# A change to a kernel

A Trainium2 kernel in Tile. Each change is traced through the code before it is run; then its result is given, and at the end why.

## The inputs

From the reference program:

~~~python
D_MODEL = 1024
BATCH = 1
SEQ = 1024
DEPTH = 1
N_BRANCH = 4
MIX_WIDTH = D_MODEL // 4
S5_GROUP_CH = 16
S5_GROUPS = MIX_WIDTH // S5_GROUP_CH
S5_STATE = 64
SGU_CHUNK = 128
SGU_GROUPS = MIX_WIDTH // 64
DN_HEAD_DIM = 64
DN_HEADS = MIX_WIDTH // DN_HEAD_DIM
DN_CONV = 4
DN_CHUNK = 64
DIFF_V_DIM = 64
DIFF_HEADS = MIX_WIDTH // DIFF_V_DIM
DIFF_QK_DIM = DIFF_V_DIM // 2
ATTN_BLOCK = 128
D_FF = 2816
FFN_CONV = 3
EPS = 1e-6
IN_SIZES = (
    MIX_WIDTH,
    2 * MIX_WIDTH,
    3 * MIX_WIDTH,
    MIX_WIDTH,
    DN_HEADS,
    DN_HEADS,
    MIX_WIDTH,
    MIX_WIDTH,
    MIX_WIDTH,
    N_BRANCH * D_MODEL,
)
N_IN = sum(IN_SIZES)
IN_SPLITS = tuple(int(s) for s in np.cumsum(IN_SIZES)[:-1])
kernel_name = 'hybrid_parallel_gated_block'
_first_inputs = setup_inputs
_narrow_inputs = setup_inputs
~~~

The reference program's inputs, by name, type and shape:

~~~text
x: float32 [1, 1024, 1024]
norm_mix_g: float32 [1, 1024]
w_in: float32 [1, 1024, 6664]
s5_lam_re: float32 [1, 16, 64]
s5_lam_im: float32 [1, 16, 64]
s5_log_step: float32 [1, 16]
s5_b_re: float32 [1, 16, 64, 16]
s5_b_im: float32 [1, 16, 64, 16]
s5_c_re: float32 [1, 16, 16, 64]
s5_c_im: float32 [1, 16, 16, 64]
s5_d: float32 [1, 256]
s5_w_glu: float32 [1, 256, 256]
s5_b_glu: float32 [1, 256]
sgu_norm_g: float32 [1, 256]
sgu_w_s: float32 [1, 4, 128, 128]
sgu_b_s: float32 [1, 4, 128]
dn_conv_w: float32 [1, 4, 768]
dn_a_log: float32 [1, 4]
dn_dt_bias: float32 [1, 4]
dn_norm_g: float32 [1, 64]
diff_lq1: float32 [1, 32]
diff_lk1: float32 [1, 32]
diff_lq2: float32 [1, 32]
diff_lk2: float32 [1, 32]
diff_norm_g: float32 [1, 64]
w_br_s5: float32 [1, 256, 1024]
w_br_sgu: float32 [1, 256, 1024]
w_br_dn: float32 [1, 256, 1024]
w_br_diff: float32 [1, 256, 1024]
w_out: float32 [1, 1024, 1024]
norm_ffn_g: float32 [1, 1024]
ffn_w_up: float32 [1, 1024, 5632]
ffn_conv_w: float32 [1, 3, 5632]
ffn_conv_b: float32 [1, 5632]
ffn_w_down: float32 [1, 2816, 1024]
norm_final_g: float32 [1024]
~~~

## The kernel

This version passes the check below. Parts that the changes do not touch are left out, as marked.

~~~python
import itertools
import math
from contextlib import ExitStack
import numpy as np
import concourse.bass as bass
import concourse.tile as tile
from concourse import mybir
from concourse._compat import with_exitstack
F32 = mybir.dt.float32
F32R = mybir.dt.float32r
BF16 = mybir.dt.bfloat16
I32 = mybir.dt.int32
AF = mybir.ActivationFunctionType
ALU = mybir.AluOpType
AX = mybir.AxisListType
PSUM = bass.MemoryType.PSUM
DRAM = bass.MemoryType.DRAM
P = 128
L = 1024
NK = 8
EPS = 1e-6
NEG = -1.0e30
GELU_C = math.sqrt(2.0 / math.pi)
LAM_INIT = 0.8 - 0.6 * math.exp(-0.3 * 0)
N_FF = 22
S5_G = 16
S5_NG = 2
SLOPES = [2.0 ** (-8.0 * (h + 1) / 4) for h in range(4)]
B_S5, B_SGU, B_DN, B_Z, B_DQ, B_DK, B_DV, B_GATE = 0, 2, 6, 12, 14, 16, 18, 20
# ... lines 30 to 35 left out
    same = row // 64 == col // 64
# ... lines 37 to 51 left out
def alibi_rows():
    t = np.arange(L)
    k = np.zeros((9, L), np.float32)
    k[0] = t % 128
    q = np.zeros((4, 9, L), np.float32)
    for j in range(8):
        k[1 + j] = t // 128 == j
        for h in range(4):
            q[h, 1 + j] = -SLOPES[h] * 128.0 * (t // 128 - j)
    for h in range(4):
        q[h, 0] = SLOPES[h]
    return k, q
class Products:
    def __init__(self, nc):
        self.nc, self.now = nc, 0.0
    def matmul(self, out, w, x, **kw):
        n = 1
        for d in x.shape[1:]:
            n *= d
        self.now += max(n, 64) * (4 if x.dtype == F32 else 1) / 2400.0
        return self.nc.tensor.matmul(out, w, x, **kw)
    def transpose(self, out, x, ident):
        self.now += 2 * x.shape[0] / 2400.0
        return self.nc.tensor.transpose(out, x, ident)
class Builder:
    def __init__(self, ctx, tc, a, out):
        self.ctx, self.tc, self.nc, self.a, self.out = ctx, tc, tc.nc, a, out
        self.n = 0
        self.pe = Products(tc.nc)
        self.early, self.started = {}, {}
    def pool(self, stack, name, bufs=1, space=None, side=None):
        kw = {} if space is None else {"space": space}
        if side is not None:
            kw["side"] = side
        return stack.enter_context(self.tc.tile_pool(name=name, bufs=bufs, **kw))
    def weave(self, *tasks):
        pe = self.pe
        ready = {g: pe.now for g in tasks}
        while ready:
# ... lines 91 to 95 left out
            wait = next(g, None)
            if wait is None:
                del ready[g]
            else:
                ready[g] = pe.now + wait
    def t(self, pool, shape, dt=F32, tag=None, bufs=None):
        self.n += 1
        kw = {} if bufs is None else {"bufs": bufs}
        return pool.tile(list(shape), dt, tag=tag, name=f"{tag}_{self.n}", **kw)
    def psums(self, stack, name, **bufs):
        self.pp = self.pool(stack, name, space=PSUM)
        self.pb = bufs
    def ps(self, tag="ps"):
        if tag not in self.pb:
            tag = "ps"
        return self.t(self.pp, [P, L if tag == "p2" else 512], F32, tag, self.pb[tag])
    def copy_to(self, eng, out, in_):
        if eng is self.nc.scalar:
            eng.copy(out, in_)
        else:
            eng.tensor_copy(out, in_)
    def split(self, hi, lo, src, e_hi=None, e_lo=None):
        self.copy_to(e_hi or self.nc.scalar, hi, src)
        (e_lo or self.nc.vector).tensor_tensor(lo, src, hi.bitcast(F32), op=ALU.subtract)
    def load_block(self, src, e_hi=None, e_lo=None, n=8, tag="w", step=8, bufs=(2, 2)):
        raw = self.t(self.wp, [P, 8, 128], F32, tag + "raw", bufs[0])
        self.nc.sync.dma_start(raw[:, :n, :], src)
        out = []
        for k0 in range(0, n, step):
            m = min(step, n - k0)
            hi = self.t(self.wp, [P, step, 128], F32R, tag + "hi", bufs[1])
            lo = self.t(self.wp, [P, step, 128], F32R, tag + "lo", bufs[1])
            self.split(hi[:, :m, :], lo[:, :m, :], raw[:, k0:k0 + m, :], e_hi, e_lo)
            out += [(hi[:, k, :], lo[:, k, :]) for k in range(m)]
        return out
    def mm3_steps(self, out, pairs):
        n, last = 0, 3 * len(pairs) - 1
        for wh, wl, xh, xl in pairs:
            for w, x in ((wh, xh), (wl, xh), (wh, xl)):
                self.pe.matmul(out, w, x, start=n == 0, stop=n == last)
                n += 1
            yield 0.0
    def mm3(self, out, pairs):
        for _ in self.mm3_steps(out, pairs):
            pass
    def dense_steps(self, w, x, evac, ps=None, first=()):
        for f in range(2):
            s = slice(512 * f, 512 * f + 512)
            if f < len(first):
                o = first[f]
            else:
                o = ps() if ps else self.ps("pd")
                yield from self.mm3_steps(o, [(wh, wl, x[0][:, k, s], x[1][:, k, s]) for k, (wh, wl) in enumerate(w)])
            evac(s, o)
    def dense(self, w, x, evac):
        for _ in self.dense_steps(w, x, evac):
            pass
    def products(self, w, s, o):
        self.mm3(o, [(wh, wl, self.h_hi[:, k, s], self.h_lo[:, k, s]) for k, (wh, wl) in enumerate(w)])
        return o
    def load_in(self, blk):
        if blk not in self.early:
            tag, bufs = ("g", (1, 2)) if blk >= B_GATE else ("w", (1, 3))
            e_lo = self.nc.gpsimd if blk >= B_GATE else self.nc.vector
            self.early[blk] = self.load_block(self.a["w_in"][blk], e_lo=e_lo, tag=tag, step=4, bufs=bufs)
        return self.early[blk]
    def gate_ps(self):
        return self.t(self.pg, [P, 512], F32, "pg", 2)
    def project(self, blk, evac):
        w = self.load_in(blk)
        ps = self.gate_ps if blk >= B_GATE else None
        yield from self.dense_steps(w, (self.h_hi, self.h_lo), evac, ps, self.started.pop(blk, ()))
    def scaled(self, out, ps, s, sc=None):
        r = self.rt[:ps.shape[0], s]
        if sc is None:
            self.nc.vector.tensor_tensor(out, ps, r, op=ALU.mult)
        else:
            self.nc.vector.scalar_tensor_tensor(out, ps, sc, r, op0=ALU.mult, op1=ALU.mult)
    def rsqrt(self, pool, v, shape, tag):
        e = self.nc.vector
        y = self.t(pool, shape, F32, tag + "y")
        a = self.t(pool, shape, F32, tag + "a")
        e.tensor_scalar(a.bitcast(I32), v.bitcast(I32), 1, None, op0=ALU.logical_shift_right)
        e.tensor_scalar(y.bitcast(I32), a.bitcast(I32), -1.0, float(0x5F3759DF), op0=ALU.mult, op1=ALU.add)
        for _ in range(3):
            e.tensor_tensor(a, y, y, op=ALU.mult)
            e.scalar_tensor_tensor(a, a, -0.5, v, op0=ALU.mult, op1=ALU.mult)
            e.scalar_tensor_tensor(y, a, 1.5, y, op0=ALU.add, op1=ALU.mult)
        return y
    def exp_small(self, pool, x, shape, tag):
        nc = self.nc
        ms = 12582912.0
        xc, n, r, q, e = (self.t(pool, shape, F32, tag + s) for s in "xnrqe")
        nc.vector.tensor_scalar(xc, x, -87.0, 88.0, op0=ALU.max, op1=ALU.min)
        nc.vector.tensor_scalar(n, xc, 1.4426950408889634, ms, op0=ALU.mult, op1=ALU.add)
# ... lines 191 to 198 left out
        return e
    def sincos_small(self, pool, th, shape, tag):
        nc = self.nc
        ms = 12582912.0
        k, r, r2, s, c, m, am, t1, t2 = (self.t(pool, shape, F32, tag + x) for x in "krwscmabd")
        v = nc.vector
        v.tensor_scalar(k, th, 2.0 / math.pi, ms, op0=ALU.mult, op1=ALU.add)
# ... lines 206 to 232 left out
    def scale_split(self, x, g, hi, lo, e_hi):
        if e_hi is self.nc.scalar:
            e_hi.activation(hi, x, AF.Copy, scale=g)
        else:
            e_hi.tensor_scalar(hi, x, g, None, op0=ALU.mult)
        self.nc.vector.scalar_tensor_tensor(lo, x, g, hi.bitcast(F32), op0=ALU.mult, op1=ALU.subtract)
    def add_square(self, pool, x, ssq, k, e_add):
        nc = self.nc
        sq = ssq if k == 0 else self.t(pool, ssq.shape, F32, "rms_sq", 2)
        nc.scalar.activation(sq, x, AF.Square)
        if k:
            e_add.tensor_tensor(ssq, ssq, sq, op=ALU.add)
    def rms_scale(self, pool, sq, ones, sc, tag="rs"):
        nc = self.nc
        chunks = [sq[:, k, :] for k in range(sq.shape[1])] if len(sq.shape) == 3 else [sq]
        n, g = sq.shape[-1] // P, ones.shape[1]
        ps = self.ps()
        for i in range(n):
            for k, x in enumerate(chunks):
                self.pe.matmul(ps[:, g * i:g * i + g], x[:, P * i:P * i + P], ones, start=k == 0, stop=k == len(chunks) - 1)
        m = self.t(pool, [P, n * g], F32, tag + "m", 1)
        nc.vector.tensor_scalar(m, ps[:, 0:n * g], sc, EPS, op0=ALU.mult, op1=ALU.add)
        return self.rsqrt(pool, m, [P, n * g], tag)
    def rms_rows(self, r, g=1):
        out = []
        for i in range(r.shape[1] // g):
            if i % 4 == 0:
                out.append(self.ps())
            for j in range(g):
                rows = slice(P // g * j, P // g * (j + 1))
                self.pe.matmul(out[-1][rows, P * (i % 4):P * (i % 4) + P], r[:, g * i + j:g * i + j + 1].to_broadcast([P, P // g]),
                                      self.ident, start=True, stop=True)
        return out
    def setup(self):
        nc, tc, ctx = self.nc, self.tc, self.ctx
        self.cp = self.pool(ctx, "const", side="left")
        self.dp = self.pool(ctx, "dram", space=DRAM)
        self.c = self.t(self.cp, [P, C_END], F32, "consts")
        self.ident = self.c[:, C_ID:C_ID + 128]
        self.ones = self.t(self.cp, [P, 1], F32, "ones")
        nc.vector.memset(self.ones, 1.0)
        nc.scalar.activation(self.t(self.cp, [P, 1], F32, "warm"), self.ones, AF.Square)
        self.cols = self.t(self.cp, [P, self.a["cols"].shape[1]], F32, "cols")
        self.rt = self.t(self.cp, [P, L], F32, "rt")
    def col(self, name, n=None):
        o, w = COLS[name]
        return self.cols[:, o:o + w]
    def norm_in(self):
        nc = self.nc
        with ExitStack() as st:
            xp = self.pool(st, "xin", side="right")
            xs = []
            for f in range(2):
                s = slice(512 * f, 512 * f + 512)
                x = self.t(xp, [P, NK, 512], F32, "x", 2)
                for k in range(0, NK, 2):
                    nc.sync.dma_start(x[:, k:k + 2, :], self.a["xT"][:, k:k + 2, s])
                xs.append(x)
                if f == 0:
                    nc.scalar.dma_start(self.cols, self.a["cols"])
                    raw = self.t(xp, [P, 8, 8], F32, "abraw")
                    nc.scalar.dma_start(raw, self.a["w_ab"])
                    nc.scalar.dma_start(self.c, self.a["consts"])
                    self.load_in(B_DN)
                    self.load_in(B_GATE)
            self.w_ab = self.t(self.cp, [P, 8, 40], F32R, "wab")
            nc.gpsimd.memset(self.w_ab.bitcast(F32), 0.0)
            nc.vector.tensor_copy(self.w_ab[:, :, 0:8], raw)
            nc.vector.tensor_tensor(self.w_ab[:, :, 32:40], raw, self.w_ab[:, :, 0:8].bitcast(F32), op=ALU.subtract)
            g = self.col("norm_mix_g")
            self.started = {"ab": [], B_DN: [], B_GATE: []}
            r = []
            for f in range(2):
                s = slice(512 * f, 512 * f + 512)
                for k in range(NK):
                    self.scale_split(xs[f][:, k, :], g[:, k:k + 1], self.h_hi[:, k, s], self.h_lo[:, k, s], nc.vector)
                self.started["ab"].append(self.ab_products(s))
                if f:
                    self.spread_scale(r[0], 0)
                self.started[B_DN].append(self.products(self.early[B_DN], s, self.ps("pd")))
                self.started[B_GATE].append(self.products(self.early[B_GATE], s, self.gate_ps()))
                ssq = self.t(xp, [P, 512], F32, "ssq", 2)
                for k in range(NK):
                    x = xs[f][:, k, :]
                    sq = ssq if k == 0 else self.t(xp, [P, 512], F32, "rms_sq", 4)
                    nc.scalar.activation(sq, x, AF.Square)
                    if k:
                        nc.vector.tensor_tensor(ssq, ssq, sq, op=ALU.add)
                r.append(self.rms_scale(xp, ssq, self.ones, 1.0 / 1024, f"rs{f}"))
            self.spread_scale(r[1], 1)
    def spread_scale(self, r, f):
        self.nc.scalar.copy(self.rt[:, 512 * f:512 * f + 512], self.rms_rows(r)[0])
    def ab_products(self, s):
        ps = self.ps()[0:40, :]
        for k in range(NK):
            self.pe.matmul(ps, self.w_ab[:, k, :], self.h_hi[:, k, s], start=k == 0, stop=False)
            self.pe.matmul(ps, self.w_ab[:, k, :], self.h_lo[:, k, s], start=False, stop=k == NK - 1)
        return ps
    def dn_scalars(self, keep, pool):
        nc = self.nc
        self.d = self.t(keep, [P, D_END], F32, "dnc")
        nc.sync.dma_start(self.d, self.a["dn_consts"])
        self.sel = self.t(keep, [32, 384], F32R, "sel")
        nc.vector.tensor_copy(self.sel, self.d[0:32, D_SEL:D_SEL + 384])
        ab = self.t(pool, [40, L], F32, "ab")
        for f in range(2):
            s = slice(512 * f, 512 * f + 512)
            self.scaled(ab[:, s], self.started["ab"][f], s)
        yield LAT["ab"]
        tk = self.t(pool, [P, 8, 40], F32, "abt")
        for f in range(2):
            pt = self.ps()
            for i in range(4):
                m = 4 * f + i
                self.pe.transpose(pt[:, 40 * i:40 * i + 40], ab[:, 128 * m:128 * m + 128], self.ident[0:40, 0:40])
            nc.vector.tensor_copy(tk[:, 4 * f:4 * f + 4, :], pt[:, 0:160].rearrange("p (m c) -> p m c", c=40))
        S = [P, 8, 4]
        cp = keep
        av = self.t(pool, [P, 8, 8], F32, "abv")
        nc.vector.tensor_tensor(av, tk[:, :, 0:8], tk[:, :, 32:40], op=ALU.add)
        beta = self.t(cp, S, F32, "beta")
        nc.scalar.activation(beta, av[:, :, 4:8], AF.Tanh, scale=0.5)
        nc.vector.tensor_scalar(beta, beta, 0.5, 0.5, op0=ALU.mult, op1=ALU.add)
        x = self.t(pool, S, F32, "spx")
        na = self.t(pool, S, F32, "spn")
        nc.vector.tensor_tensor(x, av[:, :, 0:4], self.col("dt_bias").unsqueeze(1).to_broadcast(S), op=ALU.add)
        nc.vector.tensor_scalar(na, x, -1.0, None, op0=ALU.mult)
# ... lines 360 to 382 left out
        G = self.t(cp, [P, 2, 8, 4], F32, "G")
# ... lines 384 to 390 left out
    def conv(self, c, t, s, halo, w, b=None):
        nc = self.nc
        n = halo.shape[1]
        if b is None:
            nc.scalar.activation(c[:, s], t, AF.Copy, scale=w[:, n:n + 1])
        else:
            nc.scalar.activation(c[:, s], t, AF.Identity, scale=w[:, n:n + 1], bias=b)
        for d in range(1, n + 1):
            wd = w[:, n - d:n - d + 1]
            o = c[:, s.start + d:s.stop]
            nc.vector.scalar_tensor_tensor(o, t[:, :512 - d], wd, o, op0=ALU.mult, op1=ALU.add)
            if s.start:
                o = c[:, s.start:s.start + d]
                nc.vector.scalar_tensor_tensor(o, halo[:, n - d:n], wd, o, op0=ALU.mult, op1=ALU.add)
        if s.start == 0:
            nc.vector.tensor_copy(halo, t[:, 512 - n:512])
    def dn_conv(self, pool, blk, tag):
        nc = self.nc
        cw = self.col("dn_conv_w")[:, 4 * blk:4 * blk + 4]
        c = self.t(pool, [P, L], F32, tag)
        halo = self.t(pool, [P, 3], F32, "halo", 2)
        def evac(s, ps):
            t = self.t(pool, [P, 512], F32, "silt", 1)
            self.scaled(t, ps, s)
            self.conv(c, t, s, halo, cw)
            nc.scalar.activation(t, c[:, s], AF.Tanh, scale=0.5)
            nc.vector.scalar_tensor_tensor(c[:, s], t, 1.0, c[:, s], op0=ALU.add, op1=ALU.mult)
        yield from self.project(B_DN + blk, evac)
        return c
    def dn_convs(self, pool, pr):
        self.qkv = []
        for b, tag in ((pr, "sq"), (2 + pr, "sk"), (4 + pr, "sv")):
            self.qkv.append((yield from self.dn_conv(pool, b, tag)))
    def delta_net(self, pool):
        for pr in range(2):
            yield from self.dn_pair(pool, pr, self.qkv)
    def to_tokens(self, src, f):
        pt = self.ps()
        for i in range(4):
            m = 4 * f + i
            self.pe.transpose(pt[:, 128 * i:128 * i + 128], src[:, 128 * m:128 * m + 128], self.ident)
        return pt
    def dn_pair(self, pool, pr, src):
        nc = self.nc
# ... lines 435 to 437 left out
        S = [P, 8, 2]
# ... lines 439 to 442 left out
        for f in range(2):
            ms = slice(4 * f, 4 * f + 4)
            for i, src in ((0, sq), (1, sk), (2, sv)):
                pt = self.to_tokens(src, f)
                yield LAT["tok2"]
                p4 = pt.rearrange("p (m h d) -> p m h d", m=4, h=2)
                if i < 2:
                    sqr = self.t(pool, [P, 4, 2, 64], F32, "row", 2)
# ... lines 451 to 471 left out
        sc = self.t(pool, [P, 3, 8, 2], F32, "sc3")
# ... lines 473 to 480 left out
        pt, pt2 = self.ps(), self.ps()
# ... lines 482 to 485 left out
        def row(i):
            src = (pt if i < 4 else pt2)[0:32, 128 * (i % 4):128 * (i % 4) + 128]
            r = self.t(pool, [32, 8, 128], F32R, "row", 2)
            v.tensor_tensor(r, src.unsqueeze(1).to_broadcast([32, 8, 128]), delta.unsqueeze(2).to_broadcast([32, 8, 128]), op=ALU.mult)
            return r.rearrange("p m t -> p (m t)")
        def spread(sel, r, f):
            ps = self.ps()
            self.pe.matmul(ps, self.sel[0:32, 128 * sel:128 * sel + 128], r[:, 512 * f:512 * f + 512], start=True, stop=True)
            return ps
# ... lines 495 to 513 left out
        E = self.t(pool, [P, 2, 8, 128], F32, "E")
        LT = self.t(pool, [P, 2, 8, 128], F32, "LT")
# ... lines 516 to 541 left out
        AT = E
# ... lines 543 to 545 left out
        X = self.t(pool, [64, 32, 32], F32, "row", 2)
# ... lines 547 to 575 left out
            def step(f, w, x, act):
                ps = self.ps()
                for i in range(4):
                    m = 4 * f + i
                    self.pe.matmul(ps[:, 128 * i:128 * i + 128], w[:, 8 * hh + m, :], x(i, m), start=True, stop=True)
                return ps
# ... lines 582 to 622 left out
        for f in range(2):
            ps = self.ps()
            for i in range(4):
                for hh in range(2):
                    c0 = 128 * i + 64 * hh
                    self.pe.matmul(ps[:, c0:c0 + 64], AT[:, hh, 4 * f + i, :], rk_tile[:, 4 * f + i, 0, hh, :], start=True, stop=True)
            sl = slice(4 * f, 4 * f + 4)
            v.tensor_tensor(o[:, sl, :], o[:, sl, :], ps.rearrange("p (m d) -> p m d", m=4), op=ALU.add)
        o4 = o.rearrange("p m (h d) -> p m h d", h=2)
# ... lines 632 to 642 left out
        for f in range(2):
            s = slice(512 * f, 512 * f + 512)
            pt = self.to_tokens(o.rearrange("p m d -> p (m d)"), f)
            v.scalar_tensor_tensor(y[:, s], pt, self.col("dn_norm_g"), zs[:, s], op0=ALU.mult, op1=ALU.mult)
            yield LAT["tok2"]
        nc.sync.dma_start(self.ydram[2][:, pr, :], y)
    def z_in(self):
        nc = self.nc
        self.zdram = [self.t(self.dp, [P, L], F32, f"dnz{b}") for b in range(2)]
        with ExitStack() as st:
            pool = self.pool(st, "z", side="right")
            for b in range(2):
                def evac(s, ps):
                    z, t = self.t(pool, [P, 512], F32, "z", 2), self.t(pool, [P, 512], F32, "zt", 2)
                    self.scaled(z, ps, s, 0.5)
                    nc.scalar.activation(t, z, AF.Tanh)
                    nc.vector.scalar_tensor_tensor(z, t, 1.0, z, op0=ALU.add, op1=ALU.mult)
                    nc.sync.dma_start(self.zdram[b][:, s], z)
                yield from self.project(B_Z + b, evac)
    def gelu2(self, pool, out, src, tag, n=L):
        nc = self.nc
        t = self.t(pool, [P, n], F32, tag, 1)
        nc.scalar.activation(t, src, AF.Square)
        nc.vector.tensor_scalar(t, t, 0.044715 * GELU_C, GELU_C, op0=ALU.mult, op1=ALU.add)
        nc.vector.tensor_tensor(t, t, src, op=ALU.mult)
        nc.scalar.activation(t, t, AF.Tanh)
        nc.vector.scalar_tensor_tensor(out, t, 1.0, src, op0=ALU.add, op1=ALU.mult)
    def sgu(self):
        with ExitStack() as st:
            yield from self.sgu_in(self.pool(st, "sgu", side="right"))
    def sgu_in(self, pool):
        nc = self.nc
        v = nc.vector
        ws = self.t(pool, [P, 4, 128], F32, "ws")
        nc.sync.dma_start(ws, self.a["sgu_w"])
        tri = self.t(pool, [P, 128], F32, "tri")
        nc.sync.dma_start(tri, self.a["tri"])
        nc.gpsimd.tensor_tensor(ws, ws, tri.unsqueeze(1).to_broadcast([P, 4, 128]), op=ALU.mult)
        bs = self.t(pool, [P, 2, 128], F32, "bs")
        nc.sync.dma_start(bs, self.a["sgu_b"])
        gv, gu = [], []
        def gelu(g):
            def evac(s, ps):
                self.scaled(g[:, s], ps, s)
                self.gelu2(pool, g[:, s], g[:, s], "gt", 512)
            return evac
        for b in range(2):
            g = self.t(pool, [P, L], F32, f"gv{b}")
            yield from self.project(B_SGU + 2 + b, gelu(g))
            gv.append(g)
        yield LAT["gelu"]
        vt = self.t(pool, [P, 8, 256], F32, "vt")
        st = self.t(pool, [P, 8, 6], F32, "bnst")
        mv = self.t(pool, [P, 8, 2], F32, "bnmv")
        for m2 in range(4):
            pt = self.ps()
            for i in range(2):
                m = 2 * m2 + i
                for b in range(2):
                    c0 = 256 * i + 128 * b
                    self.pe.transpose(pt[:, c0:c0 + 128], gv[b][:, 128 * m:128 * m + 128], self.ident)
            nc.scalar.copy(vt[:, 2 * m2:2 * m2 + 2, :], pt.rearrange("p (m c) -> p m c", m=2))
            for i in range(2):
                m = 2 * m2 + i
# ... lines 707 to 714 left out
        for b in range(2):
            g = self.t(pool, [P, L], F32, f"gv{b}")
            yield from self.project(B_SGU + b, gelu(g))
            gu.append(g)
        for b in range(2):
            for f in range(2):
# ... lines 721 to 725 left out
                yield LAT["mix"]
                s = slice(512 * f, 512 * f + 512)
                t = self.t(pool, [P, 4, 128], F32, "gt", 1)
                v.scalar_tensor_tensor(t, ps.rearrange("p (n t) -> p n t", n=4), self.col("sgu_norm_g")[:, b:b + 1],
# ... lines 730 to 732 left out
    def diff_in(self):
# ... lines 734 to 736 left out
        with ExitStack() as st:
            pool = self.pool(st, "dqk", side="right")
            for w, blk in (("q", B_DQ), ("k", B_DK), ("v", B_DV), ("v", B_DV + 1), ("q", B_DQ + 1), ("k", B_DK + 1)):
                b = blk % 2
                if w == "v":
                    d = self.t(self.dp, [P, L], F32, f"dv{b}")
                    self.vdram.append(d)
                else:
                    d = self.t(self.dp, [3, P, L], F32, f"dq{w}{b}")
                    self.qkdram[w, b] = d
                def evac(s, ps):
                    f = self.t(pool, [P, 512], F32, "qf", 2)
                    self.scaled(f, ps, s, 32.0 ** -0.5 if w == "q" else None)
                    if w == "v":
                        nc.sync.dma_start(d[:, s], f)
                        return
                    hi, lo = self.t(pool, [P, 512], F32R, "qh", 2), self.t(pool, [P, 512], F32R, "ql", 2)
                    self.split(hi, lo, f, nc.scalar, nc.gpsimd)
                    for i, x in enumerate((hi, hi, lo) if w == "q" else (hi, lo, hi)):
                        nc.sync.dma_start(d[i][:, s], x.bitcast(F32))
                yield from self.project(blk, evac)
    def diff(self, pool):
        nc = self.nc
        v = nc.vector
        lq = self.t(pool, [P, 2, 2, 32], F32, "lq")
# ... lines 762 to 771 left out
        cmb = self.t(pool, [P, 128], BF16, "cmb")
        v.tensor_copy(idb, self.ident)
        v.tensor_copy(cmb, self.c[:, C_CAUSAL:C_CAUSAL + 128])
        vh = self.t(pool, [P, 8, 4, 128], F32R, "vhl")
        stk = [self.diff_prep(pool, 0)]
        yield LAT["prep"]
        held = None
        for h in range(4):
            b, hl = divmod(h, 2)
            for i in range(8):
                if h or i:
                    yield max(0.0, free - self.pe.now)
                p0 = self.diff_scores(pool, i, stk[b], hl, nlam, idb, cmb)
# ... lines 785 to 830 left out
    def diff_v(self, pool, vh, b):
        vf = self.t(pool, [P, L], F32, "qkf", 1)
        self.nc.sync.dma_start(vf, self.vdram[b])
        for f in range(2):
            pt = self.to_tokens(vf, f).rearrange("p (m h d) -> p m h d", m=4, h=2)
            sl = slice(4 * f, 4 * f + 4)
            hi = vh[:, sl, 2 * b:2 * b + 2, 0:64]
            self.nc.scalar.copy(hi, pt)
            self.nc.vector.tensor_tensor(vh[:, sl, 2 * b:2 * b + 2, 64:128], pt, hi.bitcast(F32), op=ALU.subtract)
# ... lines 840 to 880 left out
        tiles = self.turned
# ... lines 882 to 904 left out
    def s5_params(self, pool, keep):
        nc = self.nc
        v = nc.vector
        S = [P, S5_G]
# ... lines 909 to 992 left out
        self.s5p = dict(pr=pr, pi=pi, b1=b1, b2=b2, c1=bc[:, 2], c2=bc[:, 3], r8=r8, ph=ph)
    def csquare(self, pool, re, im, shape, tag, tmp):
        v = self.nc.vector
        tr, ti = self.t(pool, shape, F32, tag + "r"), self.t(pool, shape, F32, tag + "i")
        v.tensor_tensor(tmp, im, im, op=ALU.mult)
        v.tensor_tensor(tr, re, re, op=ALU.mult)
        v.tensor_tensor(tr, tr, tmp, op=ALU.subtract)
        v.scalar_tensor_tensor(ti, re, 2.0, im, op0=ALU.mult, op1=ALU.mult)
        return tr, ti
    def s5_groups(self, pool, g0, NG, udram, zdram):
# ... lines 1003 to 1006 left out
        U = self.t(pool, [P, NG, 128], F32, "U")
# ... lines 1008 to 1011 left out
        def table(src1, src2, p0, n, step, sign, tag, eng):
            sh = [P, NG, n, 16]
            w = self.t(pool, [P, NG, n, 16], F32, tag)
            t = self.t(pool, [P, NG, n, 16], F32, "s5tt")
            if step < 0:
                ra, ia = pr[:, :, p0::-1], pi[:, :, p0::-1]
            else:
                ra, ia = pr[:, :, p0:p0 + n], pi[:, :, p0:p0 + n]
            eng.tensor_tensor(w, ra.unsqueeze(3).to_broadcast(sh), src1.unsqueeze(2).to_broadcast(sh), op=ALU.mult)
            eng.tensor_tensor(t, ia.unsqueeze(3).to_broadcast(sh), src2.unsqueeze(2).to_broadcast(sh), op=ALU.mult)
            eng.tensor_tensor(w, w, t, op=ALU.add if sign > 0 else ALU.subtract)
            return w
# ... lines 1024 to 1026 left out
        NA = table(c1, c2, 0, 9, 1, 1, "NA", v)
        NB = table(c2, c1, 0, 9, 1, -1, "NB", v)
        wt = []
        for W, tag, sc in ((W1, "sF", 1.0), (W2, "sG", -1.0)):
# ... lines 1031 to 1040 left out
        K = self.t(pool, [16, NG, 8, 16], F32, "sH")
# ... lines 1042 to 1046 left out
        M = self.t(pool, [P, NG, 128], F32, "M")
# ... lines 1048 to 1050 left out
        CT, ST = self.t(pool, [P, NG, 128], F32, "sA"), self.t(pool, [P, NG, 128], F32, "sB")
# ... lines 1052 to 1082 left out
        py = self.ps()
# ... lines 1084 to 1092 left out
            nc.sync.dma_start(zd[:, gs, t, :], y[16 * t:16 * t + 16])
    def s5(self):
        nc = self.nc
        v = nc.vector
        NG = S5_NG
        udram = self.t(self.dp, [256, 8, 128], F32, "s5u")
        zdram = self.t(self.dp, [256, 8, 128], F32, "s5z")
        for b in range(2):
            with ExitStack() as st:
                u = self.t(self.pool(st, "s5u", side="right"), [P, 8, 128], F32, "u")
                def evac(s, ps):
                    c = slice(s.start // 8, s.stop // 8)
                    v.tensor_tensor(u[:, :, c], ps.rearrange("p (c t) -> p t c", t=8), self.rt[:, s].rearrange("p (c t) -> p t c", t=8), op=ALU.mult)
                yield from self.project(B_S5 + b, evac)
                nc.sync.dma_start(udram[128 * b:128 * b + 128], u)
        with ExitStack() as st:
            keep = self.pool(st, "s5k", side="right")
            with ExitStack() as st2:
                self.s5_params(self.pool(st2, "s5p", side="right"), keep)
            pool = self.pool(st, "s5", side="right")
            for g0 in range(0, S5_G, NG):
                yield LAT["s5"] if g0 else LAT["s5p"]
                yield from self.s5_groups(pool, g0, NG, udram, zdram)
        yield LAT["s5z"]
        with ExitStack() as st:
# ... lines 1118 to 1122 left out
            for f in range(4):
                z = self.t(pool, [P, 2, 256], F32, "z")
                zh, zl = self.t(pool, [P, 2, 256], F32R, "zh"), self.t(pool, [P, 2, 256], F32R, "zl")
                ts = slice(2 * f, 2 * f + 2)
                for b in range(2):
                    nc.sync.dma_start(z[:, b, :], zdram[128 * b:128 * b + 128, ts, :].rearrange("p t c -> p (t c)"))
                    self.split(zh[:, b, :], zl[:, b, :], z[:, b, :], nc.scalar, nc.gpsimd)
                for b in range(2):
                    ps = self.ps()[:, 0:256]
                    self.mm3(ps, [(*w[2 * k + b], zh[:, k, :], zl[:, k, :]) for k in range(2)])
                    t = self.t(pool, [P, 256], F32, "glt", 2)
                    nc.scalar.activation(t, ps, AF.Tanh, bias=hb[:, b:b + 1], scale=0.25)
                    v.tensor_scalar(t, t, 0.25, 0.25, op0=ALU.mult, op1=ALU.add)
                    v.tensor_tensor(ys[b].rearrange("p (c t) -> p t c", t=8)[:, ts, :], t.rearrange("p (t c) -> p t c", t=2),
                                    z[:, b, :].rearrange("p (t c) -> p t c", t=2), op=ALU.mult)
                yield LAT["glu"]
            for b in range(2):
                nc.sync.dma_start(self.ydram[0][:, b, :], ys[b])
    def gates(self):
        for i in range(32):
            yield from self.gate(i)
    def gate(self, i):
        nc = self.nc
        def evac(s, ps):
            t = self.t(self.gp, [P, 512], F32, "gate", 3)
            self.scaled(t, ps, s)
            nc.scalar.activation(t, t, AF.Tanh, scale=0.5)
            nc.sync.dma_start(self.gdram[i][:, s], t)
        yield from self.project(B_GATE + i, evac)
    def merge(self, mp, mh, ml):
        nc = self.nc
        v = nc.vector
        with ExitStack() as st:
            pool = self.pool(st, "merge", side="right")
            acc = [self.t(mp, [P, L], F32, f"mg{c}") for c in range(8)]
            for b in range(4):
                yf = self.t(pool, [P, 2, L], F32, "yf", 1)
                yh, yl = self.t(pool, [P, 2, L], F32R, "yh", 2), self.t(pool, [P, 2, L], F32R, "yl", 2)
                nc.sync.dma_start(yf, self.ydram[b])
                for k in range(2):
                    self.split(yh[:, k, :], yl[:, k, :], yf[:, k, :], nc.scalar, nc.gpsimd)
                w = None
                for c in range(8):
                    if c % 4 == 0:
                        w = self.load_block(self.a["w_br"][b, c // 4])
                    g = self.t(pool, [P, L], F32, "gld", 6)
                    nc.sync.dma_start(g, self.gdram[8 * b + c])
                    def evac(s, ps):
                        if b == 0:
                            v.scalar_tensor_tensor(acc[c][:, s], g[:, s], 1.0, ps, op0=ALU.add, op1=ALU.mult)
                        else:
                            v.scalar_tensor_tensor(g[:, s], g[:, s], 1.0, ps, op0=ALU.add, op1=ALU.mult)
                            (v if (b + c) % 2 or b == 3 else nc.gpsimd).tensor_tensor(acc[c][:, s], acc[c][:, s], g[:, s], op=ALU.add)
                        if b == 3:
                            self.split(mh[:, c, s], ml[:, c, s], acc[c][:, s], nc.scalar, nc.gpsimd if c % 2 else v)
                    self.dense(w[2 * (c % 4):2 * (c % 4) + 2], (yh, yl), evac)
    def build(self):
        nc, ctx = self.nc, self.ctx
# ... lines 1181 to 1184 left out
        self.gdram = self.t(self.dp, [32, P, L], F32, "gates")
# ... lines 1186 to 1224 left out
    def branch_buffers(self):
        return [self.t(self.dp, [P, 2, L], F32, f"ybr{b}") for b in range(4)]
    def w_out(self, mp, mh, ml):
# ... lines 1228 to 1231 left out
        self.tp = self.pool(self.ctx, "tails", side="right")
        h2 = [self.t(self.h2p, [P, NK, L], F32R, n) for n in ("h2h", "h2l")]
        ssq = self.rt
        tp = self.tp
        for c in range(NK):
            x2.append(self.t(mp, [P, L], F32, f"mg{c}"))
            nc.sync.dma_start(x2[c], self.a["xT"][:, c, :])
            w = self.load_block(self.a["w_out"][c], nc.scalar, nc.gpsimd)
            g = self.col("norm_ffn_g")[:, c:c + 1]
            def evac(s, ps):
                x = x2[c][:, s]
                v.scalar_tensor_tensor(x, ps, 0.5, x, op0=ALU.mult, op1=ALU.add)
                self.scale_split(x, g, h2[0][:, c, s], h2[1][:, c, s], nc.scalar)
                self.add_square(tp, x, ssq[:, s], c, nc.gpsimd)
            self.dense(w, (mh, ml), evac)
        for f, r in enumerate(self.rms_rows(self.rms_scale(tp, ssq, self.ones, 1.0 / 1024))):
            nc.scalar.copy(self.rt[:, 512 * f:512 * f + 512], r)
        self.h_hi, self.h_lo = h2
        return x2
    def up_conv(self, pool, blk, tag):
        w = self.load_block(self.a["w_up"][blk], self.nc.scalar, self.nc.gpsimd if blk % 2 else self.nc.vector)
        cw = self.col("ffn_conv_w")[:, 3 * blk:3 * blk + 3]
        c = self.t(pool, [P, L], F32, tag, 2)
        halo = self.t(pool, [P, 2], F32, "halo", 2)
        def evac(s, ps):
            t = self.t(self.tp, [P, 512], F32, "upt", 2)
            self.scaled(t, ps, s)
            self.conv(c, t, s, halo, cw, self.col("ffn_conv_b")[:, blk:blk + 1])
        self.dense(w, (self.h_hi, self.h_lo), evac)
        return c
    def ffn(self, st, x2):
        nc = self.nc
        v = nc.vector
        gp = self.pool(st, "ffn", side="left")
        groups = [(0, 4), (4, 8), (8, 13), (13, 18), (18, 22)]
        slots = {}
        def up(i):
            val = self.up_conv(gp, i, "cv")
            gate = self.up_conv(gp, N_FF + i, "cg")
            hi, lo = self.t(gp, [P, L], F32R, "ghi", 6), self.t(gp, [P, L], F32R, "glo", 6)
            for f in range(2):
                s = slice(512 * f, 512 * f + 512)
                t = self.t(self.tp, [P, 512], F32, "upt", 2)
                nc.scalar.activation(t, gate[:, s], AF.Tanh, scale=0.5)
                v.scalar_tensor_tensor(gate[:, s], t, 1.0, gate[:, s], op0=ALU.add, op1=ALU.mult)
                v.tensor_tensor(val[:, s], val[:, s], gate[:, s], op=ALU.mult)
                self.split(hi[:, s], lo[:, s], val[:, s], nc.scalar, nc.gpsimd)
            slots[i] = hi, lo
        def add(c, q, w, ks):
            ps = self.ps()[:, 0:q.stop - q.start]
            self.mm3(ps, [(*w[k], slots[i][0][:, q], slots[i][1][:, q]) for k, i in enumerate(ks)])
            v.scalar_tensor_tensor(x2[c][:, q], ps, 0.5, x2[c][:, q], op0=ALU.mult, op1=ALU.add)
        def down(i0, i1):
            for c in range(NK):
                w = self.load_block(self.a["w_down"][c][:, i0:i1, :], nc.scalar, nc.gpsimd, n=i1 - i0)
                for f in range(2):
                    add(c, slice(512 * f, 512 * f + 512), w, range(i0, i1))
        def last(i0, i1):
            n = i1 - i0
            w = []
            for j in range(0, NK, 2):
                raw = self.t(self.wp, [P, 8, 128], F32, "wraw", 2)
                for k in range(2):
                    nc.sync.dma_start(raw[:, n * k:n * k + n, :], self.a["w_down"][j + k][:, i0:i1, :])
                p, th, tl = (self.wp, "whi", "wlo") if j < 4 else (gp, "cv", "cg")
                hi, lo = self.t(p, [P, 8, 128], F32R, th, 2), self.t(p, [P, 8, 128], F32R, tl, 2)
                self.split(hi, lo, raw, nc.scalar, nc.gpsimd)
                w += [[(hi[:, n * k + m, :], lo[:, n * k + m, :]) for m in range(n)] for k in range(2)]
            def finish(s, r):
                r = self.rms_rows(r)[0][:, 0:s.stop - s.start]
                for c in range(NK):
                    v.scalar_tensor_tensor(x2[c][:, s], x2[c][:, s], self.col("norm_final_g")[:, c:c + 1], r, op0=ALU.mult, op1=ALU.mult)
                    (nc.scalar if c % 2 else nc.sync).dma_start(self.out[:, c, s], x2[c][:, s])
            done = None
            for s in (slice(0, 512), slice(512, 768), slice(768, 1024)):
                ssq = self.t(self.tp, [P, s.stop - s.start], F32, "upt", 2)
                for c in range(NK):
                    add(c, s, w[c], range(i0, i1))
                    self.add_square(self.tp, x2[c][:, s], ssq, c, v)
                    if done and c == 3:
                        r = self.rms_scale(self.tp, done[1], self.ones, 1.0 / 1024)
                    if done and c == 7:
                        finish(done[0], r)
                done = s, ssq
            finish(done[0], self.rms_scale(self.tp, done[1], self.ones, 1.0 / 1024))
        ready = 0
        for i in range(N_FF):
            up(i)
            if ready < len(groups) and i == groups[ready][1]:
                down(*groups[ready])
                ready += 1
        last(*groups[-1])
LAT = {"ab": 1.5, "dng": 18.0, "tok": 5.0, "tok2": 0.6, "rows": 9.0, "row": 1.9, "decay": 0.5, "gram": 3.0, "gram2": 0.3, "inverse": 55.0,
       "solve": 0.9, "wT": 1.2, "state": 0.85, "u": 0.85, "out": 9.0, "gelu": 5.0, "vt": 0.3, "mix": 0.5, "s5p": 35.0, "s5": 5.0, "s5z": 14.0,
       "s5v": 2.0, "s5y": 4.0, "glu": 3.0, "dv": 6.0, "prep": 16.0, "p": 2.0, "p1": 0.5, "p2": 1.5, "pv": 1.3, "sq": 1.0, "rsqrt": 2.5}
PARTS = {"dn", "s5", "sgu", "diff", "ffn"}
COLS = {}
def lay_out(i):
    f = {k: np.asarray(x) for k, x in i.items()}
    w = f["w_in"][0]
    o_ab = 256 + 512 + 768 + 256
    blocks = lambda m, k: np.ascontiguousarray(m.reshape(k, P, -1, P).transpose(2, 1, 0, 3))
    main = np.concatenate([w[:, :o_ab], w[:, o_ab + 8:]], axis=1)
    a = {}
    a["consts"], a["dn_consts"], a["tri"] = constants()
    a["alibi_k"], a["alibi_q"] = alibi_rows()
    a["xT"] = f["x"][0].T.reshape(NK, P, L).transpose(1, 0, 2)
    a["w_in"] = blocks(main, 8)
    a["w_ab"] = w[:, o_ab:o_ab + 8].reshape(8, P, 8).transpose(1, 0, 2)
# ... lines 1341 to 1348 left out
    a["diff_l"] = np.broadcast_to(l, (P, 2, 2, 32))
    two = lambda x, y: np.concatenate([x, y], axis=0)
    lr, li, ls = f["s5_lam_re"][0].T, f["s5_lam_im"][0].T, np.broadcast_to(f["s5_log_step"][0], (P, S5_G))
    a["s5_lam"] = np.stack([two(lr, lr), two(li, li), ls], axis=1)
# ... lines 1353 to 1355 left out
    a["s5_glu"] = f["s5_w_glu"][0].reshape(2, P, 2, P).transpose(1, 0, 2, 3).reshape(P, 4, P)
    chunks = lambda x: x.reshape(-1, P).T
    taps = lambda x: x.reshape(x.shape[0], -1, P).transpose(2, 1, 0).reshape(P, -1)
    rows = lambda x: np.broadcast_to(x, (P, x.shape[0]))
    d = f["s5_d"][0].reshape(S5_G, 16).T
    cols = {
        "norm_mix_g": chunks(f["norm_mix_g"][0]), "norm_ffn_g": chunks(f["norm_ffn_g"][0]),
        "norm_final_g": chunks(f["norm_final_g"]), "dn_conv_w": taps(f["dn_conv_w"][0]),
        "dn_norm_g": np.tile(f["dn_norm_g"][0], 2)[:, None], "diff_norm_g": np.tile(f["diff_norm_g"][0], 2)[:, None],
        "sgu_norm_g": chunks(f["sgu_norm_g"][0]), "s5_b_glu": chunks(f["s5_b_glu"][0]), "s5_d": np.tile(d, (8, 1)),
# ... lines 1366 to 1375 left out
def tile_hybrid_block(ctx, tc, a, out):
    Builder(ctx, tc, a, out).build()
def kernel(**inputs):
    import concourse.bacc as bacc
    from concourse.bass_utils import run_bass_kernel_spmd
    nc = bacc.Bacc("TRN2", target_bir_lowering=False, num_devices=1)
    arrays = {f"in_{k}_dram": x for k, x in lay_out(inputs).items()}
    args = {n[3:-5]: nc.dram_tensor(n, x.shape, mybir.dt.from_np(x.dtype), kind="ExternalInput").ap() for n, x in arrays.items()}
    out = nc.dram_tensor("out_0_dram", (P, NK, L), F32, kind="ExternalOutput").ap()
    with tile.TileContext(nc) as tc:
        tile_hybrid_block(tc, args, out)
    r = run_bass_kernel_spmd(nc, [arrays], core_ids=[0])
    got = r.results[0]["out_0_dram"]
    return np.ascontiguousarray(got.transpose(2, 1, 0).reshape(1, L, 1024))
~~~

## The check

Each version is built for the chip and then run in the instruction-level simulator with its race detector on. The run must end, and the outputs must be finite and agree with the reference within bounds. A version can fail by a data race, a semaphore race, a deadlock, NaN or inf, wrong values, a read of memory that it has not written, or a refusal by the build. The simulator fills memory that was never written with NaN and refuses most reads of bytes that still belong to an earlier tile. Tile gives a tile its slot at its first write; tiles of one tag take their slots in the order in which the code first writes them, while other ready work may be reordered; a deadlock over slots is found when the kernel is built.

## Change 1, to the kernel above

~~~diff
--- before.py
+++ after.py
@@ -165,12 +165,9 @@
         w = self.load_in(blk)
         ps = self.gate_ps if blk >= B_GATE else None
         yield from self.dense_steps(w, (self.h_hi, self.h_lo), evac, ps, self.started.pop(blk, ()))
-    def scaled(self, out, ps, s, sc=None):
-        r = self.rt[:ps.shape[0], s]
-        if sc is None:
-            self.nc.vector.tensor_tensor(out, ps, r, op=ALU.mult)
-        else:
-            self.nc.vector.scalar_tensor_tensor(out, ps, sc, r, op0=ALU.mult, op1=ALU.mult)
+    def scaled(self, ps, s):
+        self.nc.vector.tensor_tensor(ps, ps, self.rt[:ps.shape[0], s], op=ALU.mult)
+        return ps
     def rsqrt(self, pool, v, shape, tag):
         e = self.nc.vector
         y = self.t(pool, shape, F32, tag + "y")
@@ -300,17 +297,18 @@
             nc.vector.tensor_copy(self.w_ab[:, :, 0:8], raw)
             nc.vector.tensor_tensor(self.w_ab[:, :, 32:40], raw, self.w_ab[:, :, 0:8].bitcast(F32), op=ALU.subtract)
             g = self.col("norm_mix_g")
-            self.started = {"ab": [], B_DN: [], B_GATE: []}
-            r = []
-            for f in range(2):
-                s = slice(512 * f, 512 * f + 512)
+            halves = [slice(512 * f, 512 * f + 512) for f in range(2)]
+            ab, dn, r = [], [], []
+            for f, s in enumerate(halves):
                 for k in range(NK):
                     self.scale_split(xs[f][:, k, :], g[:, k:k + 1], self.h_hi[:, k, s], self.h_lo[:, k, s], nc.vector)
-                self.started["ab"].append(self.ab_products(s))
+                ab.append(self.ab_products(s))
                 if f:
                     self.spread_scale(r[0], 0)
-                self.started[B_DN].append(self.products(self.early[B_DN], s, self.ps("pd")))
-                self.started[B_GATE].append(self.products(self.early[B_GATE], s, self.gate_ps()))
+                dn.append(self.products(self.early[B_DN], s, self.ps("pd")))
+                o = self.products(self.early[B_GATE], s, self.gate_ps())
+                if f:
+                    self.rescale(xs[0], g, 0)
                 ssq = self.t(xp, [P, 512], F32, "ssq", 2)
                 for k in range(NK):
                     x = xs[f][:, k, :]
@@ -319,9 +317,24 @@
                     if k:
                         nc.vector.tensor_tensor(ssq, ssq, sq, op=ALU.add)
                 r.append(self.rms_scale(xp, ssq, self.ones, 1.0 / 1024, f"rs{f}"))
+                if f == 0:
+                    g0 = o
+            self.gate_out(0, halves[0], self.scaled(g0, halves[0]))
+            self.started = {B_GATE + 1: [self.products(self.load_in(B_GATE + 1), halves[0], self.gate_ps())]}
             self.spread_scale(r[1], 1)
+            self.rescale(xs[1], g, 1)
+            self.gate_out(0, halves[1], self.scaled(o, halves[1]))
+            self.started[B_GATE + 2] = [self.products(self.load_in(B_GATE + 2), halves[0], self.gate_ps())]
+            self.started["ab"] = [self.scaled(o, s) for o, s in zip(ab, halves)]
+            self.started[B_DN] = [self.scaled(o, s) for o, s in zip(dn, halves)]
     def spread_scale(self, r, f):
         self.nc.scalar.copy(self.rt[:, 512 * f:512 * f + 512], self.rms_rows(r)[0])
+    def rescale(self, x, g, f):
+        nc = self.nc
+        s = slice(512 * f, 512 * f + 512)
+        for k in range(NK):
+            nc.vector.scalar_tensor_tensor(x[:, k, :], x[:, k, :], g[:, k:k + 1], self.rt[:, s], op0=ALU.mult, op1=ALU.mult)
+            self.split(self.h_hi[:, k, s], self.h_lo[:, k, s], x[:, k, :], nc.scalar, RESC[k % len(RESC)] and nc.vector or nc.gpsimd)
     def ab_products(self, s):
         ps = self.ps()[0:40, :]
         for k in range(NK):
@@ -337,7 +350,7 @@
         ab = self.t(pool, [40, L], F32, "ab")
         for f in range(2):
             s = slice(512 * f, 512 * f + 512)
-            self.scaled(ab[:, s], self.started["ab"][f], s)
+            nc.scalar.copy(ab[:, s], self.started["ab"][f])
         yield LAT["ab"]
         tk = self.t(pool, [P, 8, 40], F32, "abt")
         for f in range(2):
@@ -411,7 +424,7 @@
         halo = self.t(pool, [P, 3], F32, "halo", 2)
         def evac(s, ps):
             t = self.t(pool, [P, 512], F32, "silt", 1)
-            self.scaled(t, ps, s)
+            nc.scalar.copy(t, ps)
             self.conv(c, t, s, halo, cw)
             nc.scalar.activation(t, c[:, s], AF.Tanh, scale=0.5)
             nc.vector.scalar_tensor_tensor(c[:, s], t, 1.0, c[:, s], op0=ALU.add, op1=ALU.mult)
@@ -654,8 +667,8 @@
             for b in range(2):
                 def evac(s, ps):
                     z, t = self.t(pool, [P, 512], F32, "z", 2), self.t(pool, [P, 512], F32, "zt", 2)
-                    self.scaled(z, ps, s, 0.5)
-                    nc.scalar.activation(t, z, AF.Tanh)
+                    nc.scalar.activation(z, ps, AF.Copy, scale=0.5)
+                    nc.scalar.activation(t, ps, AF.Tanh, scale=0.5)
                     nc.vector.scalar_tensor_tensor(z, t, 1.0, z, op0=ALU.add, op1=ALU.mult)
                     nc.sync.dma_start(self.zdram[b][:, s], z)
                 yield from self.project(B_Z + b, evac)
@@ -683,7 +696,7 @@
         gv, gu = [], []
         def gelu(g):
             def evac(s, ps):
-                self.scaled(g[:, s], ps, s)
+                nc.scalar.copy(g[:, s], ps)
                 self.gelu2(pool, g[:, s], g[:, s], "gt", 512)
             return evac
         for b in range(2):
@@ -746,7 +759,10 @@
                     self.qkdram[w, b] = d
                 def evac(s, ps):
                     f = self.t(pool, [P, 512], F32, "qf", 2)
-                    self.scaled(f, ps, s, 32.0 ** -0.5 if w == "q" else None)
+                    if w == "q":
+                        nc.scalar.activation(f, ps, AF.Copy, scale=32.0 ** -0.5)
+                    else:
+                        nc.scalar.copy(f, ps)
                     if w == "v":
                         nc.sync.dma_start(d[:, s], f)
                         return
@@ -1102,7 +1118,7 @@
                 u = self.t(self.pool(st, "s5u", side="right"), [P, 8, 128], F32, "u")
                 def evac(s, ps):
                     c = slice(s.start // 8, s.stop // 8)
-                    v.tensor_tensor(u[:, :, c], ps.rearrange("p (c t) -> p t c", t=8), self.rt[:, s].rearrange("p (c t) -> p t c", t=8), op=ALU.mult)
+                    nc.scalar.copy(u[:, :, c], ps.rearrange("p (c t) -> p t c", t=8))
                 yield from self.project(B_S5 + b, evac)
                 nc.sync.dma_start(udram[128 * b:128 * b + 128], u)
         with ExitStack() as st:
@@ -1139,16 +1155,14 @@
             for b in range(2):
                 nc.sync.dma_start(self.ydram[0][:, b, :], ys[b])
     def gates(self):
-        for i in range(32):
+        for i in range(1, 32):
             yield from self.gate(i)
     def gate(self, i):
-        nc = self.nc
-        def evac(s, ps):
-            t = self.t(self.gp, [P, 512], F32, "gate", 3)
-            self.scaled(t, ps, s)
-            nc.scalar.activation(t, t, AF.Tanh, scale=0.5)
-            nc.sync.dma_start(self.gdram[i][:, s], t)
-        yield from self.project(B_GATE + i, evac)
+        yield from self.project(B_GATE + i, lambda s, ps: self.gate_out(i, s, ps))
+    def gate_out(self, i, s, ps):
+        t = self.t(self.gp, [P, 512], F32, "gate", 3)
+        self.nc.scalar.activation(t, ps, AF.Tanh, scale=0.5)
+        self.nc.sync.dma_start(self.gdram[i][:, s], t)
     def merge(self, mp, mh, ml):
         nc = self.nc
         v = nc.vector
@@ -1253,9 +1267,10 @@
         cw = self.col("ffn_conv_w")[:, 3 * blk:3 * blk + 3]
         c = self.t(pool, [P, L], F32, tag, 2)
         halo = self.t(pool, [P, 2], F32, "halo", 2)
+        nc = self.nc
         def evac(s, ps):
             t = self.t(self.tp, [P, 512], F32, "upt", 2)
-            self.scaled(t, ps, s)
+            nc.vector.tensor_tensor(t, ps, self.rt[:, s], op=ALU.mult)
             self.conv(c, t, s, halo, cw, self.col("ffn_conv_b")[:, blk:blk + 1])
         self.dense(w, (self.h_hi, self.h_lo), evac)
         return c
@@ -1321,6 +1336,7 @@
                 down(*groups[ready])
                 ready += 1
         last(*groups[-1])
+RESC = [0, 1]
 LAT = {"ab": 1.5, "dng": 18.0, "tok": 5.0, "tok2": 0.6, "rows": 9.0, "row": 1.9, "decay": 0.5, "gram": 3.0, "gram2": 0.3, "inverse": 55.0,
        "solve": 0.9, "wT": 1.2, "state": 0.85, "u": 0.85, "out": 9.0, "gelu": 5.0, "vt": 0.3, "mix": 0.5, "s5p": 35.0, "s5": 5.0, "s5z": 14.0,
        "s5v": 2.0, "s5y": 4.0, "glu": 3.0, "dv": 6.0, "prep": 16.0, "p": 2.0, "p1": 0.5, "p2": 1.5, "pv": 1.3, "sq": 1.0, "rsqrt": 2.5}
~~~

### Trace

1. The diff, hunk by hunk.
- `scaled` now multiplies a PSUM tile in place by `self.rt`.
- `norm_in`: half products kept in `ab`, `dn`, `g0`, `o`. `rescale(xs[0], g, 0)` runs inside trip f=1. After the loop: `gate_out` for gate 0, `load_in(B_GATE + 1)` with one half product, `spread_scale(r[1], 1)`, `rescale(xs[1], g, 1)`, `load_in(B_GATE + 2)` with one half product, then in-place scaling of `ab` and `dn`. Tags touched include `graw`, `ghi`, `glo`, `pg`, `gate`.
- New `rescale`: rewrites `x`, `h_hi`, `h_lo` for one half.
- `dn_scalars`, `dn_conv`, `z_in`, `sgu_in`, `diff_in`, `s5`: the multiply by `rt` becomes a ScalarE copy or activation.
- `gates` starts at 1; `gate` calls the new `gate_out`, whose tanh reads PSUM directly.
- `up_conv` multiplies by `rt` itself. `RESC = [0, 1]` is new.

2. `scaled` in place. `tensor_tensor(ps, ps, self.rt[:ps.shape[0], s], op=ALU.mult)` has one PSUM input, one SBUF input and an fp32 PSUM output. The Trainium skill's PSUM page allows VectorE at most one tensor input from PSUM and writes of 4-byte dtypes; both hold. `ab` has 40 partitions and takes `rt[:40]`. The groups are closed (`stop=k == NK - 1`, and `stop=n == last`) before the multiply, so no later matmul adds to the scaled data. Legal.

3. Is `rt` written before each use? In trip f=1, `spread_scale(r[0], 0)` writes `rt[:, 0:512]` before `rescale(xs[0], g, 0)` reads it. `scaled(g0, halves[0])` reads the same half. `spread_scale(r[1], 1)` writes columns 512 to 1023 before `rescale(xs[1], g, 1)` and `scaled(o, halves[1])`. Each read follows its writer in code, and Tile draws the RAW edge.

4. Does rescaling spoil earlier products? Half 0 of `h_hi` is rewritten in trip f=1, after `ab`, `dn` and the gate-0 products of half 0, all emitted in trip f=0. Squares of `xs[0]` were also taken in trip 0, before `x` is overwritten. For half 1, `rescale(xs[1], g, 1)` follows the three products and the squares of trip 1. Those three groups hold unscaled sums and each is scaled once: `g0`, `o`, then `ab` and `dn`. Blocks projected later read rescaled `h`, and their evacuations no longer multiply. Arithmetic is consistent: r is per token, hence per column.

5. `rescale` operands: `RESC[k % len(RESC)] and nc.vector or nc.gpsimd` gives GpSimd on even k and VectorE on odd k. The GpSimd subtract reads `x` and `hi.bitcast(F32)` and writes `h_lo`, all SBUF. The hi copy is on ScalarE. Nothing here touches PSUM from GpSimd.

6. Other consumers. `z_in` computes 0.5·ps and tanh(0.5·ps), the same values as before. `dn_conv` copies ps to `t`. `diff_in` applies the 32^-0.5 factor through `AF.Copy`. `s5` copies a rearranged view to `u[:, :, c]` with matching [128, 8, 64] shape. `up_conv` keeps its multiply, since `w_out` rewrites `rt`. `gates` skips 0 because both halves of gate 0 were stored in `norm_in`. `self.gp` and `self.gdram` at that point depend on `build`, partly left out; not guessed.

7. The weight slots of the gate blocks. `load_in` gives `tag, bufs = ("g", (1, 2)) if blk >= B_GATE`, with `step=4`. `load_block` runs `for k0 in range(0, n, step)` with n=8, so k0 = 0 and 4: two `ghi` tiles and two `glo` tiles per block, and each tag has `bufs[1]` = 2 slots. One block therefore fills both tags. Order of first writes:
- block 20: ghi slots A, B, loaded early;
- block 21: needs A, B freed by block 20;
- block 22: needs A, B freed by block 21.

Block 20's last readers are its two half products, both emitted before `load_in(B_GATE + 1)`. Block 21 can load.

8. Can block 22 load? Block 21's readers: `self.products(self.load_in(B_GATE + 1), halves[0], self.gate_ps())` is one half only. Its second half is made in `project(21)`, through `dense_steps`: `if f < len(first): o = first[f]` serves f=0, and f=1 runs `mm3_steps` over all eight `w` pairs of block 21. `self.early[21]` returns the same tiles. So the release of block 21's ghi and glo tiles depends on a matmul group emitted later, in `gates`, after `norm_in`. Block 22's split writes are emitted before it. Emission order alone does not prove a cycle, since ready work may be reordered: could the second half of gate 21 run ahead of block 22's load?

9. Its PSUM tile decides. `gate_ps` uses tag `pg` with 2 slots. First writes in code order:
- g0 (20, half 0): slot 0;
- o (20, half 1): slot 1;
- 21 half 0: after g0's tanh frees slot 0;
- 22 half 0: after o's tanh frees slot 1;
- 21 half 1: fifth, in `project(21)`.

Tiles of one tag are first written in code order, so 21 half 1 cannot take a slot before 22 half 0 has been first written. But 22 half 0 is a matmul group that reads block 22's ghi and glo tiles. The chain: 22 half 0 needs block 22's weights; those need block 21's ghi/glo slots; those need 21 half 1 to finish; 21 half 1 needs 22 half 0 to have its `pg` slot. That is a closed ring.

10. Does any printed line break the ring? `started.pop(blk, ())` returns one tile for 21, so f=1 is recomputed from the old weights, not reloaded. The `graw` slot (1 buffer) is freed once block 21's split has run, so the DMA of block 22 can land, but the ScalarE copy into `ghi` still has no slot. Of the gate blocks, the old code pre-started only block 20, with both halves emitted before any other gate block was loaded, so no such reader was left behind. `weave` can reorder tasks only after `norm_in` has emitted block 22's half product; it cannot move 21 half 1 ahead of it in the code order.

11. Weighing. Arithmetic, operand legality and `rt` ordering close on the printed lines. The slot ring across `ghi`/`glo` and `pg` follows from printed counts and holds on every schedule. The forecast is that the build finds a slot deadlock around block 22's weight load.

Verdict before the run: it deadlocks (chance of passing: 4 in 100).

### Result

The version deadlocked.

~~~text
DeadlockException: Deadlock detected!
Tile wraw_129_822 (needed by I-823, InstDMACopy from kernel.py::122) is waiting for a slot of tag 'wraw' of pool 'w' (bufs=1); all of that tag's slots are held by wraw_114_726.
Tile graw_340_1973 (needed by I-1974, InstDMACopy from kernel.py::122) is waiting for a slot of tag 'graw' of pool 'w' (bufs=1); all of that tag's slots are held by graw_67_487.
Tile whi_117_732 (needed by I-734, InstTensorCopy from kernel.py::114) is waiting for a slot of tag 'whi' of pool 'w' (bufs=3); all of that tag's slots are held by whi_115_728, whi_83_566, whi_85_570.
Tile ghi_68_489 (needed by I-491, InstTensorCopy from kernel.py::114) is waiting for a slot of tag 'ghi' of pool 'w' (bufs=2); all of that tag's slots are held by ghi_60_420, ghi_62_424.
Tile state_904_4631 (needed by I-4632, InstMemset from kernel.py::619) is waiting for a slot of tag 'state' of pool 'dn' (bufs=1); all of that tag's slots are held by state_403_2274.
If the tiles on a line above must be live at the same time, raise bufs= for their tag or give some of them another tag.
  line 1401, in kernel: with tile.TileContext(nc) as tc:
~~~

## Trying a fix

Steps 7 to 9 found this ring. In the message, ghi_68 is block 22's first weight tile; ghi_60 and ghi_62 are block 21's two, kept for its second half. A repair must place that second half before block 22 in the order of pg.

~~~diff
--- before.py
+++ after.py
@@ -325,5 +325,5 @@
             self.rescale(xs[1], g, 1)
             self.gate_out(0, halves[1], self.scaled(o, halves[1]))
-            self.started[B_GATE + 2] = [self.products(self.load_in(B_GATE + 2), halves[0], self.gate_ps())]
+            self.started[B_GATE + 1].append(self.products(self.load_in(B_GATE + 1), halves[1], self.gate_ps()))
             self.started["ab"] = [self.scaled(o, s) for o, s in zip(ab, halves)]
             self.started[B_DN] = [self.scaled(o, s) for o, s in zip(dn, halves)]
~~~

Block 21's second half reuses the cached weights, follows rescale(xs[1], g, 1), and takes the pg slot freed by the tanh of o. Both ghi and glo slots are then released before block 22 loads, and project(21) finds two finished halves. No tile is added to SBUF. The wraw, whi and state lines are likely consequences of the same stall; a separate fault in the left-out weave or in the in-place scaling remains the risk. Chance of passing: 85 in 100.

The patched version passed the check.

The run confirms that the build ends and the check passes; the patched version was not run on a chip. The patch cures the fault for the check. "A repair must place that second half before block 22" is too strong: by the printed counts, four slots each for `ghi` and `glo` would let block 22 load while block 21's tiles are still held, if SBUF has room for them, which the printed lines do not show. Given up is that early start, a half-0 product independent of `rescale(xs[1], g, 1)`; its replacement reads the rescaled half. The forecast guessed at left-out lines of `weave`.

## Why change 1 failed

The deciding rule is that tiles of one tag are first written in the order in which the code writes them. It comes from the check's description; the counts come from the code. Before the change, `norm_in` made both half products of block 20 and loaded no other gate block, so no unfinished reader was left on a full tag. The `graw`, `wraw`, `whi` and `state` lines look like work queued behind the ring, which is likely but not shown line by line; the check passed once the ring was gone.

On a chip. The build stops while the instructions are being ordered, so no program exists and nothing reaches a chip.

The trace in hindsight. Steps 7 to 9 decided it, and they hold: two `ghi` tiles per block against two slots, one half product left for later, and `pg` turns in code order. The message confirms the `ghi` wait and that `graw` was also stuck; it does not list `pg`, so that link rests on the code. Step 6 left `self.gp` and `self.gdram` to the omitted part of `build`; the patched version still uses both in `norm_in` and passed.

To carry over. When a change starts a second block's weights before the first block's remaining half product, count the tiles per block against the tag's buffers and check whether that remaining product must take its PSUM slot after the blocked one.
